# A change to a kernel

A Trainium2 kernel in Tile. Each change is traced through the code before it is run; then its result is given, and at the end why.

## The inputs

From the reference program:

~~~python
D_MODEL = 1024
BATCH = 1
SEQ = 512
DEPTH = 4
DEC_BATCH = 1
DEC_SEQ = 32
PAST_LEN = 256
CHUNK = 64
Q_BLOCK = 128
N_MIXERS = 3
N_A_LAYERS = (DEPTH + 2) // 3
N_B_LAYERS = (DEPTH + 1) // 3
N_C_LAYERS = DEPTH // 3
ROPE_THETA = 500000.0
EPS = 1e-6
D_SUB = 64
H_A = D_MODEL // (2 * D_SUB)
ROT_A = D_SUB // 4
H_B = 4
DQK_B = D_MODEL // (2 * H_B)
DV_B = D_MODEL // H_B
FORGET_BIAS = 3.0
H_C = 8
NOPE_C = 128
ROPE_C = 64
V_C = 128
Q_LORA = 384
KV_LORA = 256
D_FF = -(-8 * D_MODEL // (3 * 256)) * 256
kernel_name = 'hybrid_streaming_encoder_step'
~~~

The reference program's inputs, by name, type and shape:

~~~text
x_prompt: float32 [1, 512, 1024]
x_sample: float32 [1, 32, 1024]
c_prompt: float32 [1, 1024]
c_sample: float32 [1, 1024]
cache_a_k: float32 [2, 1, 256, 8, 128]
cache_a_v: float32 [2, 1, 256, 8, 128]
state_b_c: float32 [1, 1, 4, 128, 256]
state_b_n: float32 [1, 1, 4, 128]
state_b_m: float32 [1, 1, 4]
cache_c_kv: float32 [1, 1, 256, 256]
cache_c_kr: float32 [1, 1, 256, 64]
w_ada: float32 [4, 1024, 6144]
b_ada: float32 [4, 6144]
g_norm1: float32 [4, 1024]
g_norm2: float32 [4, 1024]
w_a_qkv: float32 [2, 1024, 3072]
a_lambda: float32 [2, 4, 64]
g_a_sub: float32 [2, 128]
w_a_o: float32 [2, 1024, 1024]
w_b_in: float32 [1, 1024, 3080]
b_b_gates: float32 [1, 8]
g_b_out: float32 [1, 1024]
w_b_out: float32 [1, 1024, 1024]
w_c_dq: float32 [1, 1024, 384]
g_c_q: float32 [1, 384]
w_c_uq: float32 [1, 384, 1536]
w_c_dkv: float32 [1, 1024, 320]
g_c_kv: float32 [1, 256]
w_c_ukv: float32 [1, 256, 2048]
w_c_o: float32 [1, 1024, 1024]
w_ffn_in: float32 [4, 1024, 5632]
w_ffn_out: float32 [4, 2816, 1024]
g_final: float32 [1024]
~~~

## The kernel

This version passes the check below. Parts that the changes do not touch are left out, as marked.

~~~python
import math
from contextlib import ExitStack, contextmanager
import concourse.bass as bass
import concourse.tile as tile
from concourse import mybir
from concourse._compat import with_exitstack
F32 = mybir.dt.float32
F32R = mybir.dt.float32r
AF = mybir.ActivationFunctionType
ALU = mybir.AluOpType
AX = mybir.AxisListType
PSUM = bass.MemoryType.PSUM
P = 128
D = 1024
KT = D // P
# ... lines 16 to 18 left out
T = SEQ + DEC
# ... lines 20 to 28 left out
HALVES = ((0, 256), (256, T))
# ... lines 30 to 43 left out
class Sched:
    same = {}
    def __init__(self):
        self.t = 0.0
        self.tasks = []
        self.n = 0
        self.wrote, self.read, self.busy, self.rings, self.prev = {}, {}, {}, {}, {}
        self.behind, self.first = {}, {}
        self.log, self.floor, self.idle = [], {}, []
        self.start, self.back = 0.0, BACK
    def spawn(self, prio, gen):
        self.n += 1
        self.tasks.append([prio, self.n, None, gen])
    def run(self):
        while self.tasks:
# ... lines 59 to 61 left out
            assert self.t < NEVER, "no task can go on"
# ... lines 63 to 70 left out
    def fill(self, all_of_it=False):
        for k in list(self.idle):
            while k[1] is not None:
                eng, ins, cost = k[1]
                if not all_of_it:
                    t = max(self.latest(self.wrote, a) for a in ins)
                    if self.hole(eng, t, cost, False) + cost > self.t:
# ... lines 78 to 85 left out
    def flush(self):
# ... lines 87 to 90 left out
        for eng, rows in self.busy.items():
            self.floor[eng] = max([self.floor.get(eng, 0.0)] + [b for _, b in rows])
# ... lines 93 to 99 left out
        keep, self.back = self.back, NEVER
        yield
        self.back = keep
# ... lines 103 to 124 left out
    def note(table, ap, t):
        name, spans = Sched.spans(ap)
        rows = table.setdefault(name, [])
        for p0, p1, lo, hi in spans:
            rows[:] = [r for r in rows if not (p0 <= r[0] and r[1] <= p1 and lo <= r[2] and r[3] <= hi and r[4] <= t)]
            rows.append((p0, p1, lo, hi, t))
# ... lines 131 to 153 left out
    def hole(self, eng, t, cost, take=True):
        rows = self.busy.setdefault(eng, [])
        t = max(t, self.floor.get(eng, 0.0))
        for a, b in rows:
            if a - t >= cost:
# ... lines 159 to 162 left out
        rows.append((t, t + cost))
        rows.sort()
        old = self.t - 150.0
        while rows and rows[0][1] < old:
            self.floor[eng] = max(self.floor.get(eng, 0.0), rows.pop(0)[1])
# ... lines 168 to 176 left out
    def done(self, outs, ins, read, wrote):
        for a in [*outs, *ins]:
            if getattr(self, "next", {}).get(a.tensor.name) in self.first:
                print("LATE", a.tensor.name, self.next[a.tensor.name], self.t)
        for a in ins:
            self.note(self.read, a, read)
        for o in outs:
            self.note(self.wrote, o, wrote)
    def work(self, eng, outs, ins, cost, issue):
        t = self.hole(eng, max(self.operands(outs, ins), self.start, self.t - self.back), cost)
        self.begin(outs, t)
        self.done(outs, ins, t + cost + LAG, t + cost + LAG)
        self.note_down(t, issue)
        return t + cost
    def dma(self, eng, outs, ins, size, issue):
        t = max(self.operands(outs, ins), self.start)
        if eng == "POOL":
            t = self.hole(eng, max(t, self.t - self.back), 1.05)
            ahead = 2.0
        else:
            t = max(t, self.floor.get(eng, 0.0))
            ahead = 1.4
        at = self.hole("DMA", t + ahead, max(size / 359e3, 0.06))
        if eng == "SP":
            t = at - ahead
        self.begin(outs, t)
        end = at + size / 359e3
# ... lines 204 to 208 left out
class Engine:
    def __init__(self, eng, kind, sched):
        self.eng, self.kind, self.sched = eng, kind, sched
    def cost(self, name, args, kw, outs, ins):
# ... lines 213 to 218 left out
        if self.kind == "ACT":
            c = (0.05 if psum else 0.094) + n / 1200.0
            if name == "activation":
                if hasattr(kw.get("bias"), "offset") or hasattr(kw.get("scale"), "offset"):
# ... lines 223 to 232 left out
        fast = name in ("tensor_scalar", "tensor_copy") and not psum and outs[0].dtype == F32
        return c + n / (1920.0 if fast else 960.0)
    def __getattr__(self, name):
        f = getattr(self.eng, name)
        def call(*args, **kw):
# ... lines 238 to 244 left out
            if name == "dma_start":
                a = (outs + ins)[0]
                n = 4
                for d in a.shape:
                    n *= d
                return s.dma(self.kind, outs, ins, n, lambda: f(*args, **kw))
            return s.work(self.kind, outs, ins, self.cost(name, args, kw, outs, ins), lambda: f(*args, **kw))
        return call
class Tensor:
    def __init__(self, pe, sched):
        self.pe, self.sched = pe, sched
    def _held(self, out, lhs, rhs, passes, issue, turn=False):
        m = lhs.shape[-1]
# ... lines 258 to 267 stand in the diff
        at = max(s.t, s.ready(lhs, rhs), s.writable(out) + TO_PE)
        s.t = at + cost
        s.begin((out,), at)
# ... lines 271 to 280 stand in the diff
    sched = Sched()
    V, S_, G = Engine(nc.vector, "DVE", sched), Engine(nc.scalar, "ACT", sched), Engine(nc.gpsimd, "POOL", sched)
    SP = Engine(nc.sync, "SP", sched)
    PE = Tensor(nc.tensor, sched)
    E = mybir.EngineType
    ctx.enter_context(tc.manual_schedule(engines={E.PE, E.DVE, E.Activation, E.Pool, E.SP}))
    at = -(-nc.sbuf_base // 32) * 32
    nc.alloc_sbuf_tensor("slots", [P, RAWS * D], F32)
    raws, los = (
        [nc.alloc_sbuf_tensor_at(f"{n}_{i}", [P, D], dt, offset=at + 4 * D * i).ap() for i in range(RAWS)]
        for n, dt in (("raw", F32), ("low", F32R))
    )
    Sched.same.update({lo.tensor.name: raw.tensor.name for raw, lo in zip(raws, los)})
    base = ctx.enter_context(tc.tile_pool(name="base", bufs=1))
    wp = ctx.enter_context(tc.tile_pool(name="wp", bufs=4))
    nrm = ctx.enter_context(tc.tile_pool(name="nrm", bufs=1))
# ... lines 297 to 305 left out
    class Banks:
        def __init__(self, n):
            self.last, self.shut = [None] * n, [True] * n
# ... lines 309 to 319 left out
            self.last[i], self.shut[i] = t.tensor.name, kind == "T"
            return t
        def done(self, *tiles):
            for t in tiles:
                if t.tensor.name in self.last:
                    self.shut[self.last.index(t.tensor.name)] = True
# ... lines 326 to 342 left out
    def need(*aps):
        return lambda: sched.ready(*aps)
# ... lines 345 to 352 left out
    def sb(pool, shape, tag, dt=F32, bufs=None):
        kw = {} if bufs is None else {"bufs": bufs}
        return ringed(pool.tile(list(shape), dt, tag=tag, name=nm(tag), **kw), pool, tag, bufs or 1)
# ... lines 356 to 360 left out
        return V.tensor_tensor(out=out, in0=a, in1=b, op=ALU.subtract)
    def mul(out, a, b):
        V.tensor_tensor(out=out, in0=a, in1=b, op=ALU.mult)
    def add(out, a, b):
        V.tensor_tensor(out=out, in0=a, in1=b, op=ALU.add)
    def stt(out, a, s, b, op0, op1):
        return V.scalar_tensor_tensor(out=out, in0=a, scalar=s, in1=b, op0=op0, op1=op1)
    def act(out, x, f, bias=None, scale=None, accum=None):
        kw = {}
        if bias is not None:
            kw["bias"] = bias
        if scale is not None:
            kw["scale"] = scale
        if accum is not None:
            kw["accum_out"] = accum
        return S_.activation(out, x, f, **kw)
# ... lines 377 to 379 left out
    x = base.tile([P, KT, T], F32, name="x")
    cT = base.tile([P, KT, 2], F32, name="cT")
    SP.dma_start(out=cT, in_=I["cT"])
    ident = base.tile([P, P], F32, name="ident")
    bada = base.tile([P, DEPTH, 48], F32, name="bada")
    g1 = base.tile([P, DEPTH, KT], F32, name="g1")
    g2 = base.tile([P, DEPTH, KT], F32, name="g2")
    gfin = base.tile([P, KT], F32, name="gfin")
    def base_constants():
        for t, n in ((ident, "ident"), (bada, "b_adaT"), (g1, "g1T"), (g2, "g2T"), (gfin, "gfT")):
            SP.dma_start(out=t, in_=I[n])
    eps = base.tile([P, 1], F32, name="eps")
    V.memset(eps, EPS)
    one = base.tile([P, 1], F32, name="one")
    V.memset(one, 1.0)
    ones_d = base.tile([P, P], F32, name="ones_d")
    V.memset(ones_d, 1.0 / D)
    hh = base.tile([P, KT, T], F32R, name="hh")
    hl = base.tile([P, KT, T], F32R, name="hl")
    sT = base.tile([P, KT, 32], F32, name="sT")
    V.memset(sT, 0.0)
    last_silu = act(sT[:, :, 0:2], cT, AF.Silu)
    def tables(name, after):
        with sched.not_before(after):
            S_.preload_act_table_set(name)
    tables(EXP_LN, last_silu)
    class Lock:
        def __init__(self):
            self.held = False
# ... lines 409 to 415 left out
    def all_weights():
        for l in range(DEPTH):
# ... lines 418 to 426 left out
            elif l % 3 == 1:
# ... lines 428 to 439 left out
            for bi in range(2):
                yield from (I["w_fin"][l, t, z] for t in range(11 * bi, 11 * bi + 11) for z in range(2))
                for j in range(0, KT, 2):
                    yield from (I["w_fo"][l, bi, j], I["w_fl"][l, bi, j // 2], I["w_fo"][l, bi, j + 1])
    class Feed:
        def __init__(self, aps):
            self.aps, self.raws, self.tiles, self.used, self.taken, self.his = list(aps), [], [], set(), 0, []
# ... lines 447 to 453 left out
        def more(self, n=SPLITS):
            end = min(len(self.aps), self.taken + n)
            while True:
                k = len(self.tiles)
                if k < len(self.raws):
                    raw, plain = self.raws[k]
                    if plain:
                        self.tiles.append((raw, None, k))
                        continue
                    if len(self.his) < SPLITS or self.his[-SPLITS] in self.used:
# ... lines 464 to 469 left out
                        continue
# ... lines 471 to 493 left out
    def prod(ps, a, b, start=True, stop=True):
        PE.matmul(ps, a[0], b[0], start=start, stop=False)
        PE.matmul(ps, a[1], b[0], start=False, stop=False)
        PE.matmul(ps, a[0], b[1], start=False, stop=stop)
    def units(us, started=False):
        n = len(us[0][1])
        for k in range(n):
            for ps, parts in us:
                w, xx, *gate = parts[k]
                if started and k == 0:
                    prod(ps, w, xx, start=True, stop=(n == 1))
                    continue
                if gate:
                    yield gate[0]
                yield (lambda ps=ps, xx=xx: max(sched.writable(ps), sched.ready(*xx))) if k == 0 else need(*xx)
                prod(ps, w, xx, start=(k == 0), stop=(k == n - 1))
    pending = set()
    def hparts(w, a, b):
        return [(wk(w, k), (hh[:, k, a:b], hl[:, k, a:b]), lambda k=k: NEVER if (k, a) in pending else 0.0) for k in range(KT)]
    def h_units(ws, i, pss):
        a, b = HALVES[i]
        yield from units([(ps[:, : b - a], hparts(w, a, b)) for w, ps in zip(ws, pss)])
# ... lines 516 to 518 left out
    def ada_rows(ps, raw, first=0):
# ... lines 520 to 522 left out
    def ada_pe(l, t, w, lock):
        yield every(lock.free, banks.free, need(w[0]))
        lock.take()
        ps = mmb()
        ada_rows(ps[:, :P], w[0])
        feed.drop(w)
        part = sb(nrm, [P, 288], "sq", bufs=2)[:, :P]
# ... lines 530 to 533 left out
        PE.transpose(ps2, part, ident)
        s2 = sb(nrm, [P, 2], "ada2", bufs=2)
        V.tensor_reduce(out=s2, in_=ps2.rearrange("p (g s) -> p s g", g=4)[:, 0:2, :], axis=AX.X, op=ALU.add)
        V.tensor_scalar(out=mods[l][:, t, :], in0=s2, scalar1=bada[:, l, t : t + 1], scalar2=None, op0=ALU.add)
        lock.drop()
    def ada_dve(queue, pool, sc, junk):
        for l, t in queue:
            raw = sb(pool, [P, D], "ada", bufs=2)
            SP.dma_start(out=raw, in_=I["w_adaT"][l, t])
            for s in range(2):
                yield "DVE", (raw,), 1.21
                V.tensor_tensor_reduce(
                    out=junk if s == 0 else raw,
                    in0=raw,
                    in1=sc[:, s],
                    scale=1.0,
                    scalar=bada[:, l, t : t + 1],
                    op0=ALU.mult,
                    op1=ALU.add,
                    accum_out=mods[l][:, t, s : s + 1],
                )
    def scale_of(l, which):
        a = sb(base, [P, KT, 2], "amod", bufs=2)
        g = (g1, g2)[which]
        o = 8 + 24 * which
# ... lines 559 to 578 stand in the diff
            PE.matmul(ps[:, : b - a], ones_d, self.ss[:, a:b], start=True, stop=False)
            PE.matmul(ps[:, : b - a], ones_d, self.last[a][:, : b - a], start=False, stop=True)
            act(self.rs[:, a:b], ps[:, : b - a], AF.Ln, bias=eps)
            return act(self.rs[:, a:b], self.rs[:, a:b], AF.Exp, scale=-0.5)
        def half(self, i, am, sh, silu=False):
            a, b = HALVES[i]
            done = self.rstd(a, b)
            if i and silu:
                tables(SILU, done)
            c = min(b, SEQ)
            if b == T:
                bc = [P, KT, DEC]
                t = sb(nrm, bc, "hs", bufs=1)
                G.tensor_tensor(out=t, in0=x[:, :, c:b], in1=am[:, :, 1:2].to_broadcast(bc), op=ALU.mult)
                G.tensor_tensor(out=t, in0=t, in1=self.rs[:, None, c:b].to_broadcast(bc), op=ALU.mult)
                G.tensor_tensor(out=t, in0=t, in1=sh[:, :, 1:2].to_broadcast(bc), op=ALU.add)
                S_.copy(hh[:, :, c:b], t)
                G.tensor_tensor(out=hl[:, :, c:b], in0=t, in1=hh[:, :, c:b].bitcast(F32), op=ALU.subtract)
            for j in range(KT):
                at = self.column(j, a, c, 0, am, sh)
                pending.discard((j, a))
                yield lambda: at - PACE
        def column(self, j, a, b, side, am, sh):
            t = sb(nrm, [P, 256], "ht", bufs=4)[:, : b - a]
            at = stt(t, x[:, j, a:b], am[:, j, side : side + 1], self.rs[:, a:b], ALU.mult, ALU.mult)
            act(hh[:, j, a:b], t, AF.Identity, bias=sh[:, j, side : side + 1])
            stt(hl[:, j, a:b], t, sh[:, j, side : side + 1], hh[:, j, a:b], ALU.add, ALU.subtract)
            return at
    def residual(j, half, ps, gt):
        a, b = HALVES[half]
        c = min(b, SEQ)
        r = stt(x[:, j, a:c], ps[:, : c - a], gt[:, j, 0:1], x[:, j, a:c], ALU.mult, ALU.add)
        if b == T:
            r = stt(x[:, j, c:b], ps[:, c - a : b - a], gt[:, j, 1:2], x[:, j, c:b], ALU.mult, ALU.add)
        return r
    class Cycle:
        def __init__(self, sbank, n=2):
            self.i, self.sbank, self.n = 0, sbank, n
# ... lines 617 to 624 left out
    def final_norm_task(norm, i, finish):
        a, b = HALVES[i]
        yield t_need(norm.ss[:, a:b], norm.last[a][:, : b - a])
        yield from finish(norm, i)
    def out_block(load, drop, parts, gt, get, order, norm=None, finish=None, gate=None):
        ws = {}
        final = {j: k for k, (j, _) in enumerate(order)}
        for k, (j, i) in enumerate(order):
# ... lines 633 to 636 left out
            a, b = HALVES[i]
# ... lines 638 to 643 left out
            if norm is not None:
                norm.add(j, a, b)
                if j == KT - 1:
                    pending.update((k, a) for k in range(KT))
                    sched.spawn(0, final_norm_task(norm, i, finish))
    BOTH = [(j, i) for j in range(KT) for i in range(2)]
    def last_by_half(n):
        return BOTH[: 2 * (KT - n)] + [(j, i) for i in range(2) for j in range(KT - n, KT)]
# ... lines 652 to 663 left out
    def ffn(l, finish, ada_queue):
        with ExitStack() as es:
# ... lines 666 to 669 left out
            for bi, (t0, t1) in enumerate(((0, 11), (11, 22))):
                u = {}
                def glu(t, i, pa, pb):
                    a, b = HALVES[i]
# ... lines 674 to 678 left out
                    mul(f[:, :n], pb[:, :n], s[:, :n])
# ... lines 680 to 684 left out
                while t < t1:
                    if ada_queue and bi == 0 and t == 2:
                        sc, junk = sb(fp, [P, 2, D], "sc"), sb(fp, [P, D], "junk")
                        G.dma_start(out=sc, in_=I["c_rep"])
# ... lines 689 to 693 left out
                    for i in range(2):
                        for q in ts_:
                            pss = []
                            for _ in range(2):
                                pss.append((yield from cyc.get()))
                            if wide == 1:
                                for w, ps in zip(ws[q], pss):
                                    yield from h_units([w], i, [ps])
                            else:
                                yield from h_units(ws[q], i, pss)
                            glu(q, i, *pss)
                            banks.done(*pss)
# ... lines 706 to 733 left out
                else:
                    yield from out_block(load, drop, parts, gt, cyc.get, last_by_half(2), Norm(), finish)
            sched.flush()
    def row_softmax(pool, ps, n, nk, scale, outs, masked):
# ... lines 738 to 742 left out
        V.tensor_reduce(out=mx[:, :n], in_=ps[:, :n, :nk], axis=AX.X, op=ALU.max)
        V.tensor_scalar(out=mx[:, :n], in0=mx[:, :n], scalar1=-scale, scalar2=None, op0=ALU.mult)
        for s in range(n):
            act(outs[s], ps[:, s, :nk], AF.Exp, bias=mx[:, s : s + 1], scale=scale, accum=sm[:, s : s + 1])
# ... lines 747 to 750 left out
    def times_v(pool, pr, v, po):
        pts = {}
        def turn(kt):
            n = (4 - kt) * P
            tp = t_bank()
            for qt in range(kt, 4):
                PE.transpose(tp[:, (qt - kt) * P : (qt - kt + 1) * P], pr[qt][:, kt * P : (kt + 1) * P], ident)
            pts[kt] = tuple(sb(pool, [P, 512 - 128 * (kt % 2)], f"{t}{kt % 2}", F32R)[:, :n] for t in ("pth", "ptl"))
            split(*pts[kt], tp[:, :n])
        for kt in range(2):
            yield t_need(*pr[kt:])
            turn(kt)
        for kt in range(4):
            yield need(*pts[kt])
            ks = slice(kt * P, (kt + 1) * P)
            prod(po[:, kt * P :], (v[0][:, ks], v[1][:, ks]), pts[kt], start=(kt == 0), stop=(kt == 3))
            if kt < 2:
                yield t_need(*pr[kt + 2 :])
                turn(kt + 2)
    def sample_times_v(p, vs, lock, pt, out):
        yield t_need(p)
        tp = t_bank()
        for kt in range(2):
            PE.transpose(tp[:, kt * P : (kt + 1) * P], p[:, kt * P : (kt + 1) * P], ident)
        PE.transpose(tp[:DEC, 2 * P : 3 * P], p[:, 2 * P : 2 * P + DEC], ident)
# ... lines 776 to 778 left out
        yield every(lock.free, o_free, need(pt))
# ... lines 780 to 787 left out
    class Progress:
        def __init__(self):
            self.at = {}
        def done(self, *key):
            self.at[key] = sched.t
        def count(self, *key):
            self.at[key] = self.at.get(key, 0) + 1
        def after(self, *keys):
            return lambda: 0.0 if all(k in self.at for k in keys) else NEVER
# ... lines 797 to 801 left out
    def rope_task(pool, pr, key, ps, i, hi, lo, r, perm, cos, sin, bufs=2):
        a, b = HALVES[i]
        n = b - a
        xh = sb(pool, [P, 288], "xh", F32R, bufs=bufs)[:, :n]
        xl = sb(pool, [P, 288], "xl", F32R, bufs=bufs)[:, :n]
        split(xh, xl, ps[:, :n])
        mul(r[:, a:b], ps[:, :n], cos[:, a:b])
        turning[0] += 1
        def rest():
            yield t_need(xh, xl)
            rot = t_bank()
            PE.matmul(rot[:, :n], perm, xh, start=True, stop=False)
# ... lines 814 to 816 left out
            mul(t2, rot[:, :n], sin[:, a:b])
            add(r[:, a:b], r[:, a:b], t2)
# ... lines 819 to 827 left out
    def layer_a(l, j, finish, early, first):
        lam_init = 0.8 - 0.6 * math.exp(-0.3 * l)
        with ExitStack() as es:
# ... lines 831 to 833 left out
            fetch = SP if first else G
# ... lines 835 to 838 left out
            def constants():
# ... lines 840 to 842 left out
                    fetch.dma_start(out=t, in_=src)
                S_.copy(perm, p[:, 256 : 256 + P])
                V.tensor_scalar(out=gsub, in0=gsub, scalar1=1.0 - lam_init, scalar2=None, op0=ALU.mult)
                lj, ls = at([P, 64], "lj"), at([P, 2], "ls")
                for s in range(2):
                    V.tensor_tensor_reduce(out=lj, in0=lam[:, 2 * s], in1=lam[:, 2 * s + 1], scale=1.0, scalar=0.0,
                                           op0=ALU.mult, op1=ALU.add, accum_out=ls[:, s : s + 1])
                act(ls, ls, AF.Exp)
                V.tensor_scalar(out=nlam, in0=ls[:, 1:2], scalar1=ls[:, 0:1], scalar2=lam_init,
                                op0=ALU.subtract, op1=ALU.subtract)
            scale = 64 ** -0.5
            oT, o32, st, smp = {}, {}, {}, {}
            pg = Progress()
# ... lines 856 to 862 stand in the diff
                return parts
            def first_column(k, parts, am, norm):
                ps = mmb()
                for c in range(2):
                    for g in range(2):
                        yield need(parts[2 * c + g])
                        ada_rows(ps[:, c * P : (c + 1) * P], parts[2 * c + g], 4 * g)
                part = sb(nrm, [P, 256], "ht", bufs=4)[:, : 2 * P]
                S_.copy(part, ps[:, : 2 * P])
                yield need(part)
                for g in range(2):
                    PE.transpose(ps[:, (2 + g) * P : (3 + g) * P], part[:, g * P : (g + 1) * P], ident)
                s2 = sb(nrm, [P, 2, 2], "ada4", bufs=2)
                V.tensor_reduce(out=s2, in_=ps[:, 2 * P :].rearrange("p (c g s) -> p c s g", c=2, g=4)[:, :, 0:2, :], axis=AX.X, op=ALU.add)
                banks.done(ps)
                for t, g in ((KT + k, 0), (k, 1)):
# ... lines 879 to 892 stand in the diff
                    SP.dma_start(out=x[:, 2 * n : 2 * n + 2], in_=I["xT"][:, 2 * n : 2 * n + 2])
                base_constants()
                def piece(c):
                    cols = slice(256 * c, 256 * c + 256)
                    two = sb(ap, [P, 512], "pr3", bufs=2).rearrange("p (z n) -> p z n", z=2)
                    one_ = sb(ap, [P, 256], "pr1", bufs=2)
                    SP.dma_start(out=two, in_=I["w_qkv"][0, 0, 0:2, :, cols].rearrange("z p n -> p z n"))
                    SP.dma_start(out=one_, in_=I["w_qkv"][0, 0, 2, :, cols])
# ... lines 901 to 929 stand in the diff
            def project(h):
                g, h4 = h // 4, h % 4
                if h >= 2:
                    yield pg.after(("p", h - 2))
                if h == 5:
                    yield pg.after(("smp", 0))
                ks = sb(ap, [P, 288], "ks", bufs=5)
                vs = sb(ap, [P, 3, P], "vs", bufs=5)
                def past():
                    eng = fetch if h < 5 else G
                    eng.dma_start(out=ks[:, 0:PAST], in_=I["ckT"][j, g, :, h4])
                    eng.dma_start(out=vs[:, 0:2], in_=I["cv"][j, g, :, :, h4 * P : (h4 + 1) * P])
                if not (h == 0 and first):
# ... lines 943 to 946 left out
                if h < 6:
                    o32[h] = sb(ap, [P, T], "o32", bufs=6)
# ... lines 949 to 957 left out
                def tail_k(h):
                    S_.copy(smp[h][1][:, PAST:], st[h]["rk"][:, SEQ:])
                    G.dma_start(out=O["a_k"][j, h], in_=st[h]["rk"])
                tails["q"], tails["k"] = tail_q, tail_k
                def finish_unit(z, i, ps):
                    a, b = HALVES[i]
                    if z < 2:
                        n = "qk"[z]
                        sched.spawn(1, rope_task(ap, pg, (n, h), ps, i, *s[n], s["r" + n], perm, cos, sin))
# ... lines 967 to 970 left out
                    if i == 1:
                        G.dma_start(out=O["a_v"][j, h], in_=rv)
                        sched.spawn(1, turn_v())
                def turn_v():
                    if h >= 2:
                        yield pg.after(("att", h - 2))
                    yield t_need(rv[:, :SEQ])
                    tv = t_bank()
                    for t in range(4):
                        PE.transpose(tv[:, t * P : (t + 1) * P], rv[:, t * P : (t + 1) * P], ident)
                    split(s["v"][0], s["v"][1], tv)
                    yield t_need(rv[:, SEQ:])
                    ts = t_bank()
                    PE.transpose(ts[:DEC, :P], rv[:, SEQ:], ident)
                    S_.copy(vs[:DEC, 2, :], ts[:DEC, :P])
                    pg.done("v", h)
                if not (first and h == 0):
                    ws = [feed.get() for z in range(3)] if h == 0 else None
                else:
# ... lines 990 to 999 stand in the diff
                            for w, ps in zip(ws, pss[i]):
                                w, xx, _ = hparts(w, a, b)[k]
                                yield need(*w, *xx)
                                prod(ps[:, : b - a], w, xx, start=(k == 0), stop=(k == KT - 1))
                    for i in range(2):
                        for z in range(3):
                            finish_unit(z, i, pss[i][z])
                    feed.drop(*ws)
                if h == 0 and first:
                    pass
                elif h == 0:
                    constants()
                    for i in range(2):
                        pp = pair() if i else None
                        pss = [pp[:, 0, :], pp[:, 1, :], o_bank()] if i else [mmb() for _ in ws]
                        yield from h_units(ws, i, pss)
                        for z in range(3):
                            finish_unit(z, i, pss[z])
                    feed.drop(*ws)
                else:
                    for z in range(3):
                        w = feed.get()
                        if z == 2:
                            yield pg.after(("v", h - 1))
                        for i in range(2):
                            a, b = HALVES[i]
                            parts = hparts(w, a, b)
                            yield every(rope_free(2 if z < 2 else 9), banks.free, need(*parts[0][0], *parts[0][1]))
# ... lines 1028 to 1031 left out
                        for _ in range(EARLY(h, z) if first else 0):
                            sched.spawn(1, ada_pe(l, early.pop(0), feed.get(), ada_lock))
                pg.done("proj", h)
            def combine(p, p1, rc):
                V.tensor_scalar(out=p1, in0=p1, scalar1=rc[:, 1:2], scalar2=nlam, op0=ALU.mult, op1=ALU.mult)
                stt(p, p, rc[:, 0:1], p1, ALU.mult, ALU.add)
            def attend():
                for h in range(NH):
                    yield pg.counted(2, "q", h)
                    yield pg.counted(2, "k", h)
                    if h >= 2:
                        yield pg.after(("att", h - 2))
                    q, k = st[h]["q"], st[h]["k"]
                    pr = st[h]["pr"] = prob_tiles(ap)
                    for qt in range(4):
                        nk = (qt + 1) * P
                        qs = slice(qt * P, (qt + 1) * P)
                        yield every(pair.free, need(q[0][:, qs], q[1][:, qs], k[0][:, :nk], k[1][:, :nk]))
                        both = pair()
                        for i, (u, v) in enumerate(((0, 0), (1, 0), (0, 1))):
# ... lines 1052 to 1055 left out
                        rc = row_softmax(ap, both, 2, nk, scale, (pr[qt], p1), True)
                        combine(pr[qt], p1, rc)
                    pg.done("p", h)
            def weigh():
                for h in range(NH):
                    yield pg.after(("p", h))
                    yield pg.after(("v", h))
# ... lines 1063 to 1066 left out
                    on = sb(ap, [P, 512], "on", bufs=2)
                    act(on, po, AF.Square)
                    pg.done("att", h)
                    sched.spawn(0, sub_norm(h, po, on))
            def sub_norm(h, po, on):
                if h >= 6:
                    yield pg.after(("proj", NH - 1))
                rs = sb(ap, [P, 512], "on", bufs=2)
                yield t_need(on)
                tp = t_bank()
                PE.matmul(tp, ones_d, on, start=True, stop=True)
                act(rs, tp, AF.Ln, bias=eps, scale=float(D) / P)
                act(rs, rs, AF.Exp, scale=-0.5)
                if ("proj", NH - 1) in pg.at:
                    stt(on, po, gsub, rs, ALU.mult, ALU.mult)
                    split(oT[h][0][:, :SEQ], oT[h][1][:, :SEQ], on)
                    for i in range(2):
                        pg.done("o", h, i)
                else:
                    stt(o32[h][:, :SEQ], po, gsub, rs, ALU.mult, ALU.mult)
                    pg.done("kept", h)
                lock.drop()
            def attend_sample(g):
# ... lines 1090 to 1094 left out
                yield every(pair.free, need(*[t for h in range(4) for t in smp[4 * g + h][:2]]))
# ... lines 1096 to 1103 left out
                rc = row_softmax(ap, ps, 2, nk, scale, (p, p1), False)
                combine(p, p1, rc)
                yield pg.after(*[("v", h) for h in hs])
# ... lines 1107 to 1109 left out
                ss = sb(ap, [P, 1], "ss1")
                on = sb(ap, [P, 288], "sp", bufs=2)[:, :P]
                act(on, po[:, :P], AF.Square, accum=ss)
                act(ss, ss, AF.Ln, bias=eps, scale=1.0 / P)
                act(ss, ss, AF.Exp, scale=-0.5)
                V.tensor_scalar(out=on, in0=po[:, :P], scalar1=ss, scalar2=None, op0=ALU.mult)
                lock.drop()
                yield t_need(on)
                tp = t_bank()
                PE.transpose(tp[:, :P], on, ident)
                for h in range(4):
                    c = slice(32 * h, 32 * h + 32)
                    if g == 0:
                        V.tensor_scalar(out=o32[h][:, SEQ:], in0=tp[:, c], scalar1=gsub, scalar2=None, op0=ALU.mult)
                        pg.done("kept", h, 2)
                        continue
                    oh, ol = oT[4 + h]
                    act(oh[:, SEQ:], tp[:, c], AF.Identity, scale=gsub)
# ... lines 1128 to 1130 left out
            sched.spawn(2, attend())
            sched.spawn(1, weigh())
            for g in range(2):
                sched.spawn(1, attend_sample(g))
            sched.spawn(1, mover(pg, oT, o32, {}))
# ... lines 1136 to 1138 left out
            yield pg.after(("smp", 1))
# ... lines 1140 to 1145 left out
    def head_blocks(oT, pg, gt, finish, cyc):
        for g in range(2):
            def parts(w, a, b):
                keys = ((0,),) if a == 0 else ((1,), (2,))
                return [
                    (wk(w, k), (oT[4 * g + k][0][:, a:b], oT[4 * g + k][1][:, a:b]), pg.after(*[("o", 4 * g + k, *i) for i in keys]))
# ... lines 1152 to 1155 left out
            else:
                yield from out_block(*paired(), parts, gt, cyc.get, last_by_half(NBH), Norm(), finish)
    def mover(pg, oT, o32, until):
        yield pg.after(("proj", NH - 1))
        ends = []
        for h, i in [(h, i) for i in range(3) for h in range(4)] + [(h, i) for h in (4, 5) for i in range(2)]:
            key = ("kept", h, 2) if i == 2 else ("kept", h)
            yield lambda: 0.0 if ("o", h, i) in pg.at else pg.after(key, *until.get(h, ()))()
            if ("o", h, i) in pg.at:
                continue
            c = slice(SEQ, T) if i == 2 else slice(256 * i, 256 * i + 256)
            ends.append(split(oT[h][0][:, c], oT[h][1][:, c], o32[h][:, c]))
# ... lines 1168 to 1170 left out
    def layer_b(l, finish):
        with ExitStack() as es:
            bp = es.enter_context(tc.tile_pool(name="b", bufs=1, reuse_waits="tile"))
# ... lines 1174 to 1213 left out
            def gate_half(i, ps):
                a, b = HALVES[i]
                S_.copy(gt_["ig"][:, a:b], ps[0:HB, : b - a])
                S_.copy(gt_["fx"][:, a:b], ps[32 : 32 + HB, : b - a])
            def gates():
# ... lines 1219 to 1221 left out
                V.tensor_scalar(out=ig, in0=ig, scalar1=bg[:, 0:1], scalar2=None, op0=ALU.add)
                V.tensor_scalar(out=fx, in0=fx, scalar1=bg[:, 1:2], scalar2=None, op0=ALU.add)
                act(e, fx, AF.Abs)
                act(e, e, AF.Exp, scale=-1.0)
                act(e, e, AF.Ln, bias=one[:HB])
                lf = e
                stt(lf, fx, 0.0, e, ALU.min, ALU.subtract)
                V.tensor_tensor_scan(out=bcum, data0=m01, data1=lf, initial=0.0, op0=ALU.mult, op1=ALU.add)
# ... lines 1230 to 1232 left out
                V.tensor_tensor_scan(out=pm, data0=mneg, data1=u, initial=NEG, op0=ALU.add, op1=ALU.max)
# ... lines 1234 to 1242 left out
                V.tensor_tensor_scan(out=mseq[:, 1:nT], data0=um[:, :NCH], data1=gg[:, :NCH], initial=0.0,
                                     op0=ALU.max, op1=ALU.add)
# ... lines 1245 to 1251 left out
                add(mnew[:, 1:2], ml[:, NCH:], gg[:, NCH:])
                G.dma_start(out=O["b_m"], in_=mnew)
# ... lines 1254 to 1260 left out
                act(aexp, aexp, AF.Exp, scale=-1.0)
# ... lines 1262 to 1267 left out
                act(wr, wtmp, AF.Exp)
                V.tensor_copy(rowsT[0:HB, :], u)
                etmp = e
                add(etmp, bcum, M)
                act(rowsT[64 : 64 + HB, :], etmp, AF.Exp, scale=-1.0)
# ... lines 1273 to 1278 left out
                act(dec, dec, AF.Exp)
                decb = bt([HB, HB, nT], "decb")
                mul(decb, blk, dec[:, None, :].to_broadcast([HB, HB, nT]))
                return decb, rowsT
            def turn_gates(decb, rowsT):
# ... lines 1284 to 1288 left out
                for t in range(4):
                    PE.transpose(ps[:, t * P : (t + 1) * P], rowsT[:, t * P : (t + 1) * P], ident)
# ... lines 1291 to 1306 left out
            def project(h):
                if h >= 1:
                    yield pg.after(("scores", h - 1))
                if h >= 2:
                    yield pg.after(("core", h - 2))
# ... lines 1312 to 1317 left out
                s["k"] = (sb(bp, [P, SEQ], "kh", F32R, bufs=1), sb(bp, [P, SEQ], "kl", F32R, bufs=1))
                s["kf"] = sb(bp, [P, SEQ], "kf", bufs=1)
                vh = sb(bp, [P, 4, 258], "vh", F32R, bufs=2)
                vl = sb(bp, [P, 4, 258], "vl", F32R, bufs=2)
                s["v"] = (vh, vl)
                s["sg"] = [sb(bp, [P, T], "sg", bufs=4) for _ in range(2)]
                vfs = {}
                def qk_unit(z, i, ps):
                    a, b = HALVES[i]
# ... lines 1327 to 1331 left out
                    else:
                        act(s["kf"][:, a:c], ps[:, : c - a], AF.Copy, scale=P ** -0.5)
                        split(hi[:, a:c], lo[:, a:c], s["kf"][:, a:c])
                    if b == T:
                        act(dS[:, h, :], ps[:, c - a : b - a], AF.Copy, scale=1.0 if z == 0 else P ** -0.5)
                        pg.done("qk"[z], h)
                def v_unit(vt, i, ps):
                    a, b = HALVES[i]
                    if i == 0 and vt == 0:
                        S_.copy(vh[:, :, 256:258], oz)
                        S_.copy(vl[:, :, 256:258], zz)
# ... lines 1343 to 1345 left out
                    if i == 1:
                        sched.spawn(1, turn_v(vt))
                def turn_v(vt):
# ... lines 1349 to 1351 left out
                    for t in range(4):
                        PE.transpose(tp[:, t * P : (t + 1) * P], vf[:, t * P : (t + 1) * P], ident)
                    d = slice(vt * P, (vt + 1) * P)
                    split(vh[:, :, d], vl[:, :, d], tp.rearrange("p (t d) -> p t d", t=4))
                    yield t_need(vf)
                    tp = t_bank()
                    PE.transpose(tp[:DEC, :P], vf[:, SEQ:], ident)
                    S_.copy(vS[32 * h : 32 * h + 32, d], tp[:DEC, :P])
                    pg.done("v", h, vt)
                def o_unit(vt, i, ps):
                    a, b = HALVES[i]
                    n = b - a
                    sg = s["sg"][vt]
                    e = sb(nrm, [P, 288], "sq", bufs=2)
                    act(e[:, :n], ps[:, :n], AF.Abs)
                    act(e[:, :n], e[:, :n], AF.Exp, scale=-1.0)
                    act(e[:, :n], e[:, :n], AF.Ln, bias=one)
                    stt(e[:, :n], ps[:, :n], 0.0, e[:, :n], ALU.min, ALU.subtract)
                    act(sg[:, a:b], e[:, :n], AF.Exp)
# ... lines 1371 to 1376 left out
                if h == 0:
                    ws = [feed.get() for _ in range(3)]
                    for i in range(2):
                        pss = [o_bank(), s_bank(), s_bank()] if i else [mmb() for _ in ws]
                        yield from h_units(ws, i, pss)
                        if i == 1:
                            feed.drop(*ws)
                        for z in range(2):
                            todo[z][1](i, pss[1 + z])
                            banks.done(pss[1 + z])
                        if i == 0:
                            gate_half(0, pss[0])
                            banks.done(pss[0])
                        else:
                            gate_half(1, pss[0])
                            sched.spawn(1, turn_gates(*gates()))
# ... lines 1393 to 1402 left out
            def out_rows(po, enm, n, R=slice(0, P)):
# ... lines 1404 to 1408 left out
                ss = sb(bp, [P, 1], "ssb", bufs=3)
                act(n[R], po[R, :256], AF.Square, scale=rr[R], accum=ss[R])
                act(ss[R], ss[R], AF.Ln, bias=eps[R], scale=1.0 / 256)
                act(ss[R], ss[R], AF.Exp, scale=-0.5)
                V.tensor_scalar(out=n[R], in0=po[R, :256], scalar1=rr[R], scalar2=ss[R], op0=ALU.mult, op1=ALU.mult)
            def core():
                for h in range(HB):
                    yield pg.after(("q", h), ("k", h))
                    yield pg.after(("gates",))
                    yield from scores(h)
                    pg.done("scores", h)
                    yield pg.after(("v", h, 0), ("v", h, 1))
                    if h >= 1:
                        yield pg.after(("close", h - 1))
                    yield from states(h)
                    pg.done("core", h)
                    sched.spawn(0, close(h))
                    if h % 2 == 1:
                        yield pg.after(("close", h))
                        yield from sample(h - 1, h + 1)
                        pg.done("smp", h // 2)
            def scores(h):
# ... lines 1431 to 1438 left out
                add(w, tri[:, None, :].to_broadcast(bc), tm[:, :, 0, h : h + 1].to_broadcast(bc))
                sub(w, w, psM.rearrange("p (t s) -> p t s", t=4))
                act(w, w, AF.Exp)
# ... lines 1442 to 1446 left out
                mul(w, pq.rearrange("p (t s) -> p t s", t=4), w)
# ... lines 1448 to 1452 left out
                for t in range(4):
                    PE.transpose(tk[:, t * P : (t + 1) * P], st[h]["kf"][:, t * P : (t + 1) * P], ident)
                kf = sb(bp, [P, 4, P], "wexp", bufs=2)
                mul(kf, tk.rearrange("p (t d) -> p t d", t=4), tm[:, :, 1, h : h + 1].to_broadcast(bc))
                kh = sb(bp, [P, 4, P], "kwh", F32R, bufs=1)
                kl = sb(bp, [P, 4, P], "kwl", F32R, bufs=1)
                split(kh, kl, kf)
                lock.drop()
                st[h].update(wh=wh, wl=wl, kwh=kh, kwl=kl)
            def states(h):
                q, v = st[h]["q"], st[h]["v"]
                wh, wl, kh, kl = (st[h][n] for n in ("wh", "wl", "kwh", "kwl"))
                hn = st[h]["hn"] = sb(bp, [P, 4, 256], "hn", bufs=1)
                Cp = Cr = None
                for t in range(4):
                    vt = (v[0][:, t, :], v[1][:, t, :])
                    yield every(s_bank.free, need(kh[:, t, :], kl[:, t, :], *vt))
                    pu = s_bank()
                    prod(pu[:, :258], (kh[:, t, :], kl[:, t, :]), vt)
                    yield every(o_free, need(wh[:, t, :], wl[:, t, :], *vt))
# ... lines 1473 to 1479 left out
                    else:
                        c = slice(t * P, (t + 1) * P)
                        yield every(s_bank.free, need(*Cr))
                        pi = s_bank()
                        prod(pi[:, :258], (q[0][:, c], q[1][:, c]), Cr)
                        stt(Cn, Cp, dec_bc[:, h, t : t + 1], pu[:, :258], ALU.mult, ALU.add)
# ... lines 1486 to 1488 left out
                    if Cp is not None:
                        stt(nd, pi[:, :258], tm[:, t, 3, h : h + 1], nd, ALU.mult, ALU.add)
# ... lines 1491 to 1591 left out
    def layer_c(l, finish):
        with ExitStack() as es:
            cp = es.enter_context(tc.tile_pool(name="c", bufs=1, reuse_waits="tile"))
# ... lines 1595 to 1608 left out
            scale = 192 ** -0.5
# ... lines 1610 to 1618 left out
            smp, oT, o32, qr, st = {}, {}, {}, {}, {}
            lock = Lock()
            class Latent:
                def __init__(self, key, n, g, hi, lo, keep):
                    self.key, self.n, self.g, self.hi, self.lo, self.keep = key, n, g, hi, lo, keep
                    self.f = [sb(cp, [P, T], "lat", bufs=4) for _ in range(n)]
                    self.pm = {}
                def tile(self, i, half, ps):
                    a, b = HALVES[half]
                    w = b - a
                    sq = sb(nrm, [P, 288], "sq", bufs=2)
# ... lines 1630 to 1632 left out
                def add(self, i, half, sq):
                    a, b = HALVES[half]
                    w = b - a
                    yield every(*([s_bank.free] if i == 0 else []), need(sq))
                    if i == 0:
                        self.pm[half] = s_bank()
                    PE.matmul(self.pm[half][:, :w], ones_d, sq[:, :w], start=(i == 0), stop=(i == self.n - 1))
                    if i == self.n - 1:
                        rs = sb(cp, [P, 288], "t2", bufs=1)
                        act(rs[:, :w], self.pm[half][:, :w], AF.Ln, bias=eps, scale=float(D) / (self.n * P))
                        act(rs[:, :w], rs[:, :w], AF.Exp, scale=-0.5)
                        for k in range(self.n):
                            f = self.f[k][:, a:b]
                            stt(f, f, self.g[:, k : k + 1], rs[:, :w], ALU.mult, ALU.mult)
                            split(self.hi[:, k, a:b], self.lo[:, k, a:b], f)
                        if self.keep is not None and half == 1:
                            for k in range(self.n):
                                G.dma_start(out=self.keep[k], in_=self.f[k])
                        pg.done(self.key, half)
            def head_inputs():
# ... lines 1653 to 1666 left out
                for i in range(2):
                    pss = [o_bank() if i and z == 0 else mmb() for z in range(3)]
# ... lines 1669 to 1701 left out
                    o32[h] = sb(cp, [P, T], "o32", bufs=6)
# ... lines 1703 to 1818 left out
            def attend_sample(g):
# ... lines 1820 to 1837 left out
                on = sb(cp, [P, P], "spo")
# ... lines 1839 to 1899 left out
def _layouts(d):
# ... lines 1901 to 1994 left out
    ss = np.zeros((HB, P), f)
# ... lines 1996 to 2042 left out
~~~

## The check

Each version is built for the chip and then run in the instruction-level simulator with its race detector on. The run must end, and the outputs must be finite and agree with the reference within bounds. A version can fail by a data race, a semaphore race, a deadlock, NaN or inf, wrong values, a read of memory that it has not written, or a refusal by the build. The simulator fills memory that was never written with NaN and refuses most reads of bytes that still belong to an earlier tile. Tile gives a tile its slot at its first write; tiles of one tag take their slots in the order in which the code first writes them, while other ready work may be reordered; a deadlock over slots is found when the kernel is built.

## Change 1, to the kernel above

~~~diff
--- before.py
+++ after.py
@@ -258,10 +258,12 @@
         n = 1
         for d in rhs.shape[1:]:
             n *= d
-        if m <= 32 and passes == 2 and not turn:
-            cost = 0.027
+        if turn:
+            cost = max(m, n) / 1200.0 + 0.0025
+        elif m <= 32 and passes == 4:
+            cost = 0.073
         else:
-            cost = max(m / 1200.0, passes * n / 2400.0) + 0.0025
+            cost = max(passes * m / 2400.0, m / 1200.0, passes * n / 2400.0) + 0.0025
         s = self.sched
         if s.t < COLD:
             cost *= 2
@@ -271,10 +273,10 @@
         s.done((out,), (lhs, rhs), s.t + 0.2, s.t + 0.2)
         s.note_down(at, issue)
     def matmul(self, out, lhsT, rhs, start, stop):
-        self._held(out, lhsT, rhs, 1 if lhsT.dtype == F32R else 2,
+        self._held(out, lhsT, rhs, 1 if lhsT.dtype == F32R else 4,
                    lambda: self.pe.matmul(out, lhsT, rhs, start=start, stop=stop))
     def transpose(self, out, in_, ident):
-        self._held(out, in_, ident, 2, lambda: self.pe.transpose(out, in_, ident), True)
+        self._held(out, in_, ident, 0, lambda: self.pe.transpose(out, in_, ident), True)
 @with_exitstack
 def tile_trunk(ctx: ExitStack, tc: tile.TileContext, I, O):
     nc = tc.nc
@@ -559,20 +561,20 @@
         stt(a, mods[l][:, o : o + 8, :], 1.0, g[:, l, :, None].to_broadcast([P, KT, 2]), ALU.add, ALU.mult)
         return a
     class Norm:
-        def __init__(self, sums=True):
-            self.ss = sb(nrm, [P, T], "ss", bufs=1) if sums else None
+        def __init__(self):
+            self.ss = sb(nrm, [P, T], "ss", bufs=1)
             self.rs = sb(nrm, [P, T], "rs", bufs=1)
             self.last = {}
-        def add(self, j, a, b):
+        def add(self, j, a, b, eng=None, whole=False):
             if j == 0:
                 act(self.ss[:, a:b], x[:, j, a:b], AF.Square)
                 return
             sq = sb(nrm, [P, 288], "sq", bufs=2)
             act(sq[:, : b - a], x[:, j, a:b], AF.Square)
-            if j == KT - 1:
+            if j == KT - 1 and not whole:
                 self.last[a] = sq
             else:
-                eng = G if j < KT - 2 else V
+                eng = eng or (G if j < KT - 2 else V)
                 eng.tensor_tensor(out=self.ss[:, a:b], in0=self.ss[:, a:b], in1=sq[:, : b - a], op=ALU.add)
         def rstd(self, a, b):
             ps = t_bank()
@@ -856,7 +858,7 @@
             lock, ada_lock = Lock(), Lock()
             def first_rows(k):
                 parts = []
-                for i, tags, bufs in ((KT + k, ("o32", "o32"), 6), (k, ("vh", "vl"), 2)):
+                for i, tags, bufs in ((KT + k, ("o32", "o32"), 6), (k, (("vh", "vl"), ("kh", "kl"))[k % 2], 2)):
                     for g in range(2):
                         parts.append(sb(ap, [P, 512], tags[g], bufs=bufs))
                         SP.dma_start(out=parts[-1], in_=I["w_ada0"][i, :, 512 * g : 512 * g + 512])
@@ -879,14 +881,17 @@
                     V.tensor_scalar(out=mods[l][:, t, :], in0=s2[:, g], scalar1=bada[:, l, t : t + 1], scalar2=None, op0=ALU.add)
                 V.tensor_scalar(out=am[:, k, :], in0=mods[l][:, KT + k, :], scalar1=1.0, scalar2=g1[:, l, k : k + 1], op0=ALU.add, op1=ALU.mult)
                 sh = mods[l][:, 0:8, :]
+                yield pg.after(("rs",))
                 for a, b in HALVES:
                     norm.column(k, a, min(b, SEQ), 0, am, sh)
                 norm.column(k, SEQ, T, 1, am, sh)
                 pg.done("in", k)
             def warm_up(ps):
-                yield need(ones_d)
+                w = sb(ap, [P, 288], "xh", F32R, bufs=2)[:, :256]
+                V.memset(w, 1.0)
+                yield need(w)
                 while sched.t < WARM:
-                    PE.matmul(ps, ones_d, ones_d, start=True, stop=True)
+                    PE.matmul(ps, w[:, :P], w, start=True, stop=True)
                     yield None
             def first_input(ws, am, norm, pss, past):
                 for n in range(4):
@@ -901,29 +906,34 @@
                     for w, raw in zip(ws, (two[:, 0], two[:, 1], one_)):
                         split(w[0][:, cols], w[1][:, cols], raw)
                     pg.done("w", c)
-                rows = {0: first_rows(0)}
-                for k in range(KT):
+                def sums():
+                    for k in range(KT):
+                        for i, (a, b) in enumerate(HALVES):
+                            if i == 0:
+                                norm.add(k, a, b, V, k == KT - 1)
+                                continue
+                            sq = sb(ap, [P, 512], "on", bufs=2)[:, : b - a]
+                            act(sq, x[:, k, a:b], AF.Square)
+                            yield need(sq)
+                            PE.matmul(pss[1][0][:, : b - a], ones_d, sq, start=(k == 0), stop=(k == KT - 1))
+                    a, b = HALVES[0]
+                    yield need(norm.ss[:, a:b])
+                    PE.matmul(pss[0][0][:, : b - a], ones_d, norm.ss[:, a:b], start=True, stop=True)
                     for i, (a, b) in enumerate(HALVES):
-                        sq = sb(ap, [P, 512], "on", bufs=2)[:, : b - a] if i else sb(nrm, [P, 288], "sq", bufs=2)[:, : b - a]
-                        if i == 0:
-                            act(sq, x[:, k, a:b], AF.Square)
-                        else:
-                            mul(sq, x[:, k, a:b], x[:, k, a:b])
-                        yield need(sq)
-                        PE.matmul(pss[i][0][:, : b - a], ones_d, sq, start=(k == 0), stop=(k == KT - 1))
-                for i, (a, b) in enumerate(HALVES):
-                    act(norm.rs[:, a:b], pss[i][0][:, : b - a], AF.Ln, bias=eps)
-                    act(norm.rs[:, a:b], norm.rs[:, a:b], AF.Exp, scale=-0.5)
-                pg.done("rs")
+                        act(norm.rs[:, a:b], pss[i][0][:, : b - a], AF.Ln, bias=eps)
+                        act(norm.rs[:, a:b], norm.rs[:, a:b], AF.Exp, scale=-0.5)
+                    pg.done("rs")
+                sched.spawn(0, sums())
+                rows = {k: first_rows(k) for k in range(2)}
                 piece(0)
-                rows[1] = first_rows(1)
+                rows[2] = first_rows(2)
                 for k in range(KT):
                     yield from first_column(k, rows.pop(k), am, norm)
                     if k < 3:
                         piece(k + 1)
-                    if k + 2 < KT:
-                        rows[k + 2] = first_rows(k + 2)
-                    if k + 3 == KT:
+                    if k + 3 < KT:
+                        rows[k + 3] = first_rows(k + 3)
+                    if k + 4 == KT:
                         constants()
                         feed.more()
                         past()
@@ -990,10 +1000,10 @@
                     pp = pair()
                     pss = [[mmb() for _ in range(3)], [pp[:, 0, :], pp[:, 1, :], o_bank()]]
                     am = sb(base, [P, KT, 2], "amod", bufs=2)
-                    norm = Norm(False)
+                    norm = Norm()
                     ws = feed.first(3)
                     sched.spawn(0, first_input(ws, am, norm, pss, past))
-                    sched.spawn(99, warm_up(pss[0][2][:, :P]))
+                    sched.spawn(99, warm_up(pss[0][2][:, :256]))
                     for k in range(KT):
                         yield pg.after(("in", k), ("w", k // 2))
                         for i, (a, b) in enumerate(HALVES):
~~~

### Trace

1. Hunks in order.
   - `_held`: cost formulas only. `matmul` passes 4 where it passed 2, and `transpose` passes 0.
   - `Norm.__init__`: `ss` is always allocated (tag "ss", pool `nrm`, bufs=1). `add` gains `eng` and `whole`.
   - `first_rows`: odd k moves to tags "kh"/"kl".
   - `first_column`: gains a wait on ("rs",).
   - `warm_up`: new tile `w` (tag "xh", F32R, 256 columns), a memset, and matmuls into 256 columns of `pss[0][2]`.
   - `first_input`: the sums become a spawned task. Rows are fetched three deep, and constants move from k=5 to k=4.
   - `project`: uses `Norm()`, and passes `[:, :256]` to the warm-up.

2. Cost model. Do the formulas alter any instruction? `cost` feeds only `s.t = at + cost` and the logged time. With passes 0, `turn` takes its own branch, so no zero cost appears. Every start still takes `max(s.t, s.ready(lhs, rhs), s.writable(out) + TO_PE)`, so a reader is placed after its writer whatever the costs are. Orders shift across the kernel, and operands stay ordered.

3. `Norm.add`. `eng = eng or (G if j < KT - 2 else V)`: truth of an `Engine` object is looked up on its class, so the custom `__getattr__` is not consulted and V is truthy. Other callers pass neither argument and keep the old path.
   - k=0: `act(self.ss[:, 0:256], ...)` writes `ss` first.
   - k=3: `sq` is squared, then V adds it to `ss`.
   - k=7: `whole` is True, so `j == KT - 1 and not whole` is False and V adds it too.
   All eight columns are in `ss[:, 0:256]`; `last` is neither set nor read here. The unwritten 256:544 of `ss` is not read, because half 1 goes through `pss[1][0]`.

4. Half 1 and the final sum. The k=0 matmul has start=True, k=7 has stop=True, and each is preceded by `yield need(sq)`. `pss[0][0]` receives one start/stop matmul over `norm.ss[:, 0:256]`. With `ones_d` holding 1/D this is the mean of squares; Ln with `eps` and Exp at -0.5 give the reciprocal root, as before. `pss[0][0]` and `pss[1][0]` come from different allocations, an `mmb()` and a `pair()`, so one start flag does not clear the other's group. The PSUM page puts that clearing at bank by quadrant.

5. Can the projection's k=0 matmul overwrite `pss[0][0]` before the Ln reads it? Projection waits for `pg.after(("in", 0), ("w", 0))`. ("in", 0) is set after `yield pg.after(("rs",))`, and "rs" is set after both Ln reads have been logged. `writable(out)` then covers the read. That wait restores the order which the old inline code gave.

6. Does the new wait lock up? `done("rs")` stores key `("rs",)` and `after(("rs",))` looks up the same tuple. `sums` is spawned at priority 0 before any `first_column`, and needs only x, `ss`, "sq", "on" and banks already held. x is issued by SP before any row, and `first_input` does not hold "on". No cycle follows.

7. Row tiles by slot.
   - Before the loop: rows 0, 1 and 2 take six "o32" slots out of 6. Row 0 takes vh/vl, row 1 kh/kl, row 2 vh/vl.
   - After column 0: row 3 takes kh/kl slot two, and "o32" slots freed by row 0.
   - After column 4: row 7 follows row 5 in kh/kl.
   Each reuse comes after the matmuls and transposes of the column that frees it. Row 4 reuses row 0's vh slot after column 1, by which time row 0 is consumed. The loop drops no row: `k + 3 < KT` fetches 3 to 7, and `k + 4 == KT` fires once, at k=4.

8. Head 0's own "kh"/"kl" are written by rope tasks spawned after all eight columns, so their first writes follow row 7's. The declarations of those tags in layer A are left out, so their size and bufs cannot be checked. "vh"/"vl" already served rows in the same way.

9. Constants at k=4 instead of 5: `constants()`, `feed.more()` and `past()` issue their loads one column earlier. Head 0's rope tasks come after column 7, so `perm`, `cos` and `sin` still come first. The operands they touch are tracked.

10. Warm-up widths. `w[:, :P]` is 128 stationary columns and `w` is 256 moving. The output is 256 fp32, 1 KiB of a 2 KiB bank. `need(w)` follows the memset, so there is no unwritten read. Tag "xh" has bufs=2 and shape [P, 288] F32R in rope too. Its later reuse waits for the warm-up's last matmul, which does not depend on rope.

11. Could warm-up with start=True erase projection's partial sum in `pss[0][2]`? The loop ends at `WARM`, whose value is left out. The task has priority 99 and the bank is unchanged, and column 0 still waits for all of x and the sums. The printed lines do not show the two meeting.

12. Is `V.memset(w, 1.0)` legal with `w` F32R? Every other printed memset targets F32: `eps`, `one`, `ones_d`, `sT`. Printed F32R constants are made by a copy instead. `S_.copy(perm, ...)` feeds the rotation matmul, and `S_.copy(vh[:, :, 256:258], oz)` and `S_.copy(vl[:, :, 256:258], zz)` put constant columns into F32R tiles, where a direct memset would have been shorter. `hh`, `hl`, `xh` and `xl` are written by copies, activations or tensor ops. So the change adds the first printed fill that names the F32R type as its output. The value 1.0 is exact, so rounding is no issue; what remains is whether the instruction accepts that output type. The Trainium skill does not say. No `bitcast(F32)` stands on the operand, although `half` uses one when it reads `hh` on another engine. Nothing printed closes this.

13. Weighing. Sums, waits, row slots and PSUM groups trace cleanly. The open places are the memset's F32R output, met at the build on every schedule, then the unseen kh/kl declarations and `WARM`. The memset is met first, and the passing code's habit of copying constants into F32R points towards a refusal. The forecast is that the build refuses the fill of `w`; if that type is accepted, the version most likely passes.

Verdict before the run: the build refuses it (chance of passing: 39 in 100).

### Result

The version was refused by the build.

~~~text
AssertionError: memset: ap has dtype dt.float32r, which MEMSET cannot write (the compiler back end fails NEFF generation with NCC_IXCG864, an ISA check); memset a float32 bitcast of the access pattern instead, ap.bitcast(dt.float32), which fills it with the constant's float32 bits (a float32r matmul truncates the low 12 mantissa bits of whatever the tile holds)
  line 1883, in main: yield from layer_a(l, l // 3, after_mixer, list(range(16, 40)) if l == 0 else [], l == 0)
  line 1150, in layer_a: sched.flush()
  line 89, in flush: issue()
  line 251, in <lambda>: return s.work(self.kind, outs, ins, self.cost(name, args, kw, outs, ins), lambda: f(*args, **kw))
~~~

## Trying a fix

Step 12 found this fault. The message's `dt.float32r`, which MEMSET cannot write, is the type of `w` in `warm_up`, filled by `V.memset(w, 1.0)`. The fill has to name a float32 bitcast of the same bytes; the matmuls and `need(w)` can keep the F32R tile.

~~~diff
--- before.py
+++ after.py
@@ -889,5 +889,5 @@
             def warm_up(ps):
                 w = sb(ap, [P, 288], "xh", F32R, bufs=2)[:, :256]
-                V.memset(w, 1.0)
+                V.memset(w.bitcast(F32), 1.0)
                 yield need(w)
                 while sched.t < WARM:
~~~

The bitcast gives the fill an accepted type, and 1.0 has zero low mantissa bits, so truncation changes nothing. `half` already bitcasts a slice of `hh` in the same way. The bookkeeping goes by tensor name, which a bitcast most likely keeps, so `need(w)` still finds the write. The refusal came while instructions were being issued, so later faults may have been hidden: the kh/kl sizes and counts, the three-deep rows and the value of `WARM`. Chance of passing: 77 in 100.

The patched version passed the check.

The run confirms the one-line patch and the step it rests on. The patch cures the fault for the check: `w` keeps its type and its 256 columns, no wait is added, and nothing of the change is given up. Among the printed lines no other memset needs the same mending. The other hunks passed together with it, so none is proven alone, and the patched version was not run on a chip.

## Why change 1 failed

The rule that decides the case comes from the build's message: a memset may not name float32r as its output type, whatever the value or the shape.

The earlier `warm_up` was protected because it multiplied `ones_d`, an F32 tile. The other printed memsets (`eps`, `one`, `sT`) also write F32 tiles. The repair alters only the type under which the fill addresses the bytes.

On a chip. The build refuses this version, so no program exists and nothing reaches a chip.

The trace in hindsight. The forecast was right, by the real cause. Step 12 decided it: it set the F32R output beside the F32 targets of every other printed memset. Step 13 inferred the refusal from the code's habit of copying constants into F32R tiles; the rule itself came with the message.

Two steps have false words. Step 3: "`sq` is squared"; `x[:, j, a:b]` is squared into `sq`. Step 6: "needs only x, `ss`, "sq", "on" and banks already held"; `sums` also reads `ones_d` and `eps` and writes `norm.rs`.

Steps 8 and 11 rested on left-out lines: the "kh"/"kl" declarations and `WARM`. These were doubts, not faults: the patched version keeps those lines and passed, so the check does not object to them. The refused build alone settled neither.

To carry over. When a change fills a float32r tile by memset, check the output dtype the instruction is given: here the builder refuses float32r and accepts the fill through a float32 bitcast of the access pattern.
